# A change to a kernel

A Trainium2 kernel in raw Bass. Each change is traced through the code before it is run; then its result is given, and at the end why.

## The inputs

From the reference program:

~~~python
D_MODEL = 1024
BATCH = 1
SEQ = 512
DEPTH = 1
EPS = 1e-5
GLA_HEADS = 4
GLA_DK = 128
GLA_DV = 256
GLA_RANK = 16
GLA_TAU = 16.0
GLA_CHUNK = 64
GLA_QK_DIM = GLA_HEADS * GLA_DK
GLA_V_DIM = GLA_HEADS * GLA_DV
SSD_DINNER = 2 * D_MODEL
SSD_HEADDIM = 64
SSD_HEADS = SSD_DINNER // SSD_HEADDIM
SSD_GROUPS = 4
SSD_HPG = SSD_HEADS // SSD_GROUPS
SSD_STATE = 128
SSD_CONV = 4
SSD_CONV_PAD = (1, 2)
SSD_CHUNK = 64
SSD_BC_DIM = SSD_GROUPS * SSD_STATE
SSD_CONV_DIM = SSD_DINNER + 2 * SSD_BC_DIM
N_EXPERTS = 32
TOP_K = 4
D_FF = D_MODEL
SWIGLU_LIMIT = 7.0
SWIGLU_ALPHA = 1.702
MOE_BLOCK = 128
IN_WIDTHS = (GLA_QK_DIM, GLA_QK_DIM, GLA_V_DIM, GLA_V_DIM, GLA_RANK, GLA_RANK,
             SSD_DINNER, SSD_CONV_DIM, 2 * SSD_HEADS, D_MODEL, D_MODEL)
D_IN_PROJ = sum(IN_WIDTHS)
kernel_name = 'hybrid_gla_ssd_moe_block'
_drawn_inputs = setup_inputs
def setup_inputs(seed: int = 0) -> dict:
    key = jax.random.key(seed)
    ks = iter(jax.random.split(key, 32))
    nrm = lambda shape, scale: jax.random.normal(next(ks), shape, jnp.float32) * scale
    gain = lambda shape: 1.0 + nrm(shape, 0.02)
    L = DEPTH
    u = jax.random.uniform(next(ks), (2, L, SSD_HEADS), jnp.float32)
    dt0 = jnp.exp(u * (math.log(0.1) - math.log(0.001)) + math.log(0.001))
    dt_bias = dt0 + jnp.log(-jnp.expm1(-dt0))
    a_log = jnp.log(jax.random.uniform(next(ks), (2, L, SSD_HEADS), jnp.float32, 1.0, 16.0))
    return {
        'x': nrm((BATCH, SEQ, D_MODEL), 1.0),
        'norm_mix_g': gain((L, D_MODEL)),
        'w_in': nrm((L, D_MODEL, D_IN_PROJ), D_MODEL ** -0.5),
        'gla_fw2_f': nrm((L, GLA_RANK, GLA_QK_DIM), GLA_RANK ** -0.5),
        'gla_fb_f': nrm((L, GLA_QK_DIM), 0.1),
        'gla_fw2_b': nrm((L, GLA_RANK, GLA_QK_DIM), GLA_RANK ** -0.5),
        'gla_fb_b': nrm((L, GLA_QK_DIM), 0.1),
        'gla_norm_g': gain((L, GLA_DV)),
        'conv_w': nrm((L, SSD_CONV, SSD_CONV_DIM), SSD_CONV ** -0.5),
        'conv_b': nrm((L, SSD_CONV_DIM), 0.02),
        'dt_bias_f': dt_bias[0],
        'dt_bias_b': dt_bias[1],
        'a_log_f': a_log[0],
        'a_log_b': a_log[1],
        'ssd_d': 1.0 + nrm((L, SSD_HEADS), 0.1),
        'ssd_norm_g': gain((L, SSD_DINNER)),
        'w_up_gla': nrm((L, GLA_V_DIM, D_MODEL), GLA_V_DIM ** -0.5),
        'w_up_ssd': nrm((L, SSD_DINNER, D_MODEL), SSD_DINNER ** -0.5),
        'w_out': nrm((L, D_MODEL, D_MODEL), D_MODEL ** -0.5),
        'norm_ffn_g': gain((L, D_MODEL)),
        'w_router': nrm((L, D_MODEL, N_EXPERTS), D_MODEL ** -0.5),
        'b_router': nrm((L, N_EXPERTS), 0.01),
        'w1': nrm((L, N_EXPERTS, D_MODEL, 2 * D_FF), D_MODEL ** -0.5),
        'b1': nrm((L, N_EXPERTS, 2 * D_FF), 0.01),
        'w2': nrm((L, N_EXPERTS, D_FF, D_MODEL), D_FF ** -0.5),
        'b2': nrm((L, N_EXPERTS, D_MODEL), 0.01),
        'norm_final_g': gain((D_MODEL,)),
    }
def setup_inputs(seed=0):
    import zlib
    import numpy as np
    out = dict(_drawn_inputs(seed))
    spreads = {}
    factors = {'gla_norm_g': 2.956, 'b1': 8.0, 'b2': 8.0, 'norm_final_g': 2.845}
    for name, (base, spread) in spreads.items():
        noise = np.random.default_rng([zlib.crc32(name.encode()), seed]).standard_normal(out[name].shape)
        drawn = base * np.exp(spread * noise) if base else spread * noise
        out[name] = jnp.asarray(drawn.astype(out[name].dtype))
    for name, factor in factors.items():
        out[name] = (out[name] * factor).astype(out[name].dtype)
    return out
~~~

## The kernel

This version passes the check below. Parts that the changes do not touch are left out, as marked.

~~~python
import numpy as np
from contextlib import ExitStack
import concourse.bass as bass
from concourse import mybir
F32 = mybir.dt.float32
I32 = mybir.dt.int32
F32R = mybir.dt.float32r
U32 = mybir.dt.uint32
ACT = mybir.ActivationFunctionType
ALU = mybir.AluOpType
AX = mybir.AxisListType
P = 128
SEQ = 512
D = 1024
NT = SEQ // P
NK = D // P
EPS = 1e-5
HEADS, DK, DV, RANK, TAU = 4, 128, 256, 16, 16.0
CH = 64
NCH = SEQ // CH
DIN, HD, SH, GR, NS = 2048, 64, 32, 4, 128
HPG = SH // GR
GW = DIN // GR
TAPS = 4
NCT = (DIN + 2 * GR * NS) // P
# ... lines 26 to 35 left out
NE, TOPK, DFF = 32, 4, 1024
# ... lines 37 to 46 left out
KG = P // CH
R_MIX, R_FFN, R_SSD, R_GLA, R_FBF, R_FBB = 0, 8, 16, 32, 34, 38
N_PAR = 42
N_HEAD = (0, 8, 12, 20)
# ... lines 51 to 54 left out
RAWS, SPLIT = 3, 4
# ... lines 56 to 70 left out
def build(nc, x, norm_mix_g, w_in, fw2_f, fb_f, fw2_b, fb_b, gla_norm_g, conv_w, conv_b, dt_bias_f,
          dt_bias_b, a_log_f, a_log_b, ssd_d, ssd_norm_g, w_up_gla, w_up_ssd, w_out, norm_ffn_g,
          w_router, b_router, w1, b1, w2, b2, norm_final_g, out):
    with ExitStack() as ctx:
# ... lines 75 to 81 left out
        ps = ctx.enter_context(nc.psum_tensor("ps", [P, 8, 512], F32))
        cum_d = nc.dram_tensor("cum_rows", (NT, GR, 2, HPG, P), F32).ap()
# ... lines 84 to 87 left out
        ident = sb("ident", P)
# ... lines 89 to 92 left out
        par = sb("par", N_PAR)
        conv_par = sb("conv_par", (TAPS + 1) * NCT)
        consts = sb("consts", 3 * 64 + SH + NE)
        dtb_bc = consts[:, 0:64]
# ... lines 97 to 99 left out
        stat = sb("stat", 64)
# ... lines 101 to 103 left out
        def at(name, off, cols, dt=F32):
# ... lines 105 to 107 left out
        xh, xl = (a[:, :].rearrange("p (k t) -> p k t", k=NK) for a in (xn_hi, xn_lo))
        raw_t = at("unit_raw", AT_RAW, RAWS * D)
        u_high, u_low = at("unit_high", AT_HI, SPLIT * D, F32R), at("unit_low", AT_LO, SPLIT * D, F32R)
        T = at("temps", AT_T, N_ARENA - AT_T)
# ... lines 112 to 159 left out
        raw_in = [sem(f"raw_in{i}") for i in range(RAWS)]
# ... lines 161 to 163 left out
        pc_taken = sem("pc_taken")
        def load(sp, n):
            if n >= RAWS:
                sp.wait_ge(u_lo, n - RAWS + 1)
            w, col, row = sources[n]
            sp.dma_start(raw(n).rearrange("p (k n) -> p k n", k=NK),
                         w[row:row + D, col:col + P].rearrange("(k p) n -> p k n", p=P)).then_inc(raw_in[n % RAWS], 16)
        def split_high(act, n):
            act.wait_ge(raw_in[n % RAWS], 16 * (n // RAWS + 1))
            if N_OUT <= n < N_OUT + 4:
                act.wait_ge(pc_ready, N_UG)
                dst = w0_hi[:, slot_cols(n)]
            else:
                if n >= N_OUT + 4:
                    act.wait_ge(pc_ready, n - 8 + 1)
                elif n >= SPLIT:
                    act.wait_ge(pc_ready, last_piece(n - SPLIT) + 1)
                dst = u_high[:, slot_cols(n)]
            nc.scalar.activation(dst, raw(n), ACT.Copy).then_inc(u_hi, 1)
        def split_low(v, n):
            v.wait_ge(u_hi, n + 1)
            h, l = (w0_hi, w0_lo) if N_OUT <= n < N_OUT + 4 else (u_high, u_low)
            nc.vector.tensor_tensor(l[:, slot_cols(n)], raw(n), h[:, slot_cols(n)].bitcast(F32), ALU.subtract).then_inc(u_lo, 1)
        def three(dst, still, moving, first=True, last=True):
# ... lines 188 to 191 left out
        def tokens(t):
            return slice(t * P, (t + 1) * P)
        def piece(pe, n):
            pe.wait_ge(u_lo, last_unit(n) + 1)
            if n >= 2:
                pe.wait_ge(pc_taken, n - 1)
            t = pieces[n][2]
            for k in range(NK):
                if quad_of(n) is None:
                    still, moving = (unit_high(n)[:, k, :], unit_low(n)[:, k, :]), (xh[:, k, :], xl[:, k, :])
                else:
                    still, moving = (xh[:, k, tokens(t)], xl[:, k, tokens(t)]), (four(u_high, k), four(u_low, k))
                last = three(ps[:, n % 2, :], still, moving, k == 0, k == NK - 1)
            last.then_inc(pc_ready, 1)
        def piece_take(act, n):
            kind, i, j = pieces[n]
            act.wait_ge(pc_ready, n + 1)
# ... lines 209 to 224 stand in the diff
                op = nc.scalar.activation((z_odd if i % 2 else z_even)[:, j, :], src, ACT.Silu)
            elif kind == "x":
                if i:
                    act.wait_ge(cv_taps, 18 * i)
                op = nc.scalar.activation(x_raw[:, j, 1:1 + SEQ], src, ACT.Copy)
# ... lines 230 to 238 left out
            op.then_inc(pc_taken, 1)
        x_in = [sem(f"x_in{t}") for t in range(NT)]
        par_in = sem("par_in")
        bc_in = sem("bc_in")
        small_in = sem("small_in")
        fw_in = sem("fw_in")
        zeroed = sem("zeroed")
# ... lines 246 to 248 left out
        par_ok = sem("par_ok")
        x_sq = sem("x_sq")
        x_ms = sem("x_ms")
        x_sc = sem("x_sc")
        xT_ps = sem("xT_ps")
        xT_hi = sem("xT_hi")
        xT_lo = sem("xT_lo")
# ... lines 256 to 258 left out
        small_a = sem("small_a")
        dtT_ps = sem("dtT_ps")
        gate_ps = sem("gate_ps")
        gate_a = sem("gate_a")
        gate_z = sem("gate_z")
        gate_ls = sem("gate_ls")
        dta_ok = sem("dta_ok")
        cum_ps = sem("cum_ps")
        cum_v = sem("cum_v")
        scan_ok = sem("scan_ok")
        dt_a = sem("dt_a")
        dt_v = sem("dt_v")
        cumT_out = sem("cumT_out")
        g_diff = sem("g_diff")
        g_exp = sem("g_exp")
        g_dec = sem("g_dec")
        g_qk = sem("g_qk")
# ... lines 276 to 280 left out
        st_ok = sem("st_ok")
        o_ps = sem("o_ps")
# ... lines 283 to 300 left out
        lsB = T[:, 0:4096]
        xw3 = T[:, 0:NT * D].rearrange("p (t d) -> p t d", t=NT)
        after_raws = used[0]
        cumg = take(2 * HEADS * SEQ)
        qk0, r0, v0 = take(2 * SEQ), take(2 * SEQ), take(NT * 2 * DV)
        at_lsA = used[0]
        qk1, r1, v1 = take(2 * SEQ), take(2 * SEQ), take(NT * 2 * DV)
        lsA = T[:, at_lsA:at_lsA + 4096]
        qk_w = [[a[:, 0:SEQ], a[:, SEQ:2 * SEQ]] for a in (qk0, qk1)]
        r_w = [a.rearrange("p (j t) -> p j t", j=2) for a in (r0, r1)]
# ... lines 311 to 313 left out
        QS, KS, QI, KD, OFF = range(5)
        g_e = [[take(SEQ) for _ in range(5)] for _ in range(2)]
# ... lines 316 to 321 left out
        dec = take(2 * NT).rearrange("p (d t) -> p d t", d=2)
# ... lines 323 to 327 left out
        reset = take(SEQ)
        wS3 = T[:, at_ge:at_ge + NK * P].rearrange("p (k n) -> p k n", k=NK)
        ws_raw = T[:, at_ge:at_ge + NK * P]
        ws_high, ws_low = (at(n, AT_T + at_ge + i * D, D, F32R) for i, n in ((1, "ws_high"), (2, "ws_low")))
        junk = T[:, at_ge + 3 * D:at_ge + 4 * D]
        lr_T, fw2 = T[:, at_gd:at_gd + SEQ], T[:, at_gd + SEQ:at_gd + 2 * SEQ]
        dt_T = T[:, at_gd + 2 * SEQ:at_gd + 3 * SEQ]
        par_rows = T[:, at_gd + 3 * SEQ:at_gd + 3 * SEQ + 2 * P]
# ... lines 336 to 343 stand in the diff
        def by_chunk(ap):
            return ap.rearrange("p (c i) -> p c i", i=CH)
        def by_tile(ap):
            return ap.rearrange("p (t i) -> p t i", t=NT)
        def by_half(ap):
            return ap.rearrange("p (t u i) -> p t u i", t=NT, u=KG)
# ... lines 350 to 355 left out
        def takes(act, ns):
            for n in ns:
                piece_take(act, n)
                a = quad_of(n)
                if a is None:
                    split_high(act, n + SPLIT)
                elif n == a + 3:
                    for u in range(4):
                        split_high(act, a + SPLIT + u)
        def gla_pe(pe, h):
# ... lines 366 to 368 left out
            def transposes(d):
                pe.wait_ge(g_qk, h * 12 + 6 * d + 1)
# ... lines 371 to 374 left out
                for t in range(NT):
                    last = nc.tensor.transpose(ps[:, 3, t * P:(t + 1) * P], g_e[d][KD][:, t * P:(t + 1) * P], ident[:])
                last.then_inc(kd_ps, 1)
            transposes(0)
# ... lines 379 to 384 stand in the diff
                    i = slice(c * CH, (c + 1) * CH)
                    nc.tensor.matmul(ps[half_rows(c % KG), 2, to:to + CH], g_e[d][KS][:, i], g_e[d][QS][:, i], start=True, stop=True)
                for t in range(NT):
                    off = by_half(g_e[d][OFF])[:, t]
                    last = nc.tensor.matmul(off_at(d)[:, t, :], off[:, d, :], off[:, 1 - d, :], start=True, stop=True)
            last.then_inc(s_ps, 1)
            for n in at_step["score"]:
                piece(pe, n)
            transposes(1)
            for n in at_step["kd"]:
                piece(pe, n)
            pe.wait_ge(s_sel, h * 5 + 5)
            pe.wait_ge(pc_taken, N_HEAD[h - h % 2] + 6)
            if h:
                pe.wait_ge(o_v, h * 6)
            vs = slice((h % 2) * DV, (h % 2 + 1) * DV)
# ... lines 401 to 408 stand in the diff
                    if s:
                        pe.wait_ge(st_ok, h * 6 + 2 * (s - 1) + d + 1)
                        last = nc.tensor.matmul(o_at(t), g_e[d][QI][:, tokens(t)], g_st[d],
# ... lines 412 to 417 left out
            last.then_inc(o_ps, 1)
            for n in at_step["end"]:
                piece(pe, n)
            pe.wait_ge(o_v, h * 6 + 6)
            for j in range(2):
                for t in range(NT):
                    last = nc.tensor.transpose(ps[:, 3 - j, t * P:(t + 1) * P], o_n[:, t, j * P:(j + 1) * P], ident[:])
                last.then_inc(oT_ps, 1)
        def gla_exps(act, h, d):
            at_b = h * SEQ + d * HEADS * SEQ
            if h:
                act.wait_ge(o_ps, h)
            nc.scalar.activation(g_e[d][QI], cumg[:, at_b:at_b + SEQ], ACT.Exp, scale=1.0 / TAU).then_inc(g_exp, 1)
            act.wait_ge(g_diff, h * 8 + 4 * d + 4)
            nc.scalar.activation(g_e[d][KD], g_e[d][KD], ACT.Exp, scale=1.0 / TAU).then_inc(g_exp, 1)
            nc.scalar.activation(g_e[d][KS], g_e[d][QS], ACT.Exp, scale=-1.0 / TAU).then_inc(g_exp, 1)
            act.wait_ge(g_exp, h * 10 + 5 * d + 3)
            nc.scalar.activation(g_e[d][QS], g_e[d][QS], ACT.Exp, scale=1.0 / TAU).then_inc(g_exp, 1)
# ... lines 436 to 445 stand in the diff
                nc.scalar.activation(kd_n[:, d], ps[:, 3, :].rearrange("p (t n) -> p t n", t=NT), ACT.Copy).then_inc(kd_ok, 1)
            keep_kd(0)
            takes(act, at_step["score"])
            keep_kd(1)
            takes(act, at_step["kd"])
            if h == 0:
                dt_exps(act)
            takes(act, at_step[0])
            takes(act, at_step[1])
            act.wait_ge(o_ps, h + 1)
            for t in range(NT):
                if t or h:
                    act.wait_ge(o_sq, h * 5 + t)
                nc.scalar.activation(o_junk, ps[:, 4 + t // 2, (t % 2) * DV:(t % 2 + 1) * DV], ACT.Square,
# ... lines 460 to 465 stand in the diff
                takes(act, at_step["end"][:-1])
                split_high(act, at_step["end"][-1] + SPLIT)
                piece_take(act, at_step["end"][-1])
            if h:
                act.wait_ge(o_out, 32 * h)
# ... lines 471 to 511 stand in the diff
            if h:
                v.wait_ge(s_sel, h * 5)
            nc.vector.copy_predicated(s_m, gmask.bitcast(U32), ps[:, 2, :]).then_inc(s_sel, 1)
            for u in range(KG):
# ... lines 516 to 518 left out
            for u in range(KG):
                rows = half_rows(u)
                both = s_m[rows, :].rearrange("p (d t i) -> p d t i", d=2, t=NT)
                nc.vector.tensor_tensor(s_w[rows, :, rows], both[:, 0], both[:, 1], ALU.add).then_inc(s_sel, 1)
            for n in splits["scan"]:
                split_low(v, n)
            for s in range(NT - 1):
                for d in range(2):
                    t = (s, NT - 1 - s)[d]
                    v.wait_ge(st_ps, h * 6 + 2 * s + d + 1)
                    if s == 0:
                        if h:
                            v.wait_ge(st_ok, h * 6)
                        nc.vector.tensor_copy(g_st[d], ps[:, 6 + d, 0:DV]).then_inc(st_ok, 1)
                    else:
                        v.wait_ge(st_ok, h * 6 + 2 * (s - 1) + d + 1)
                        nc.vector.scalar_tensor_tensor(g_st[d], g_st[d], dec[:, d, t:t + 1], ps[:, 6 + d, 0:DV],
                                                       ALU.mult, ALU.add).then_inc(st_ok, 1)
# ... lines 537 to 541 left out
            if h == 0:
                v.wait_ge(dt_a, 7)
                nc.vector.tensor_tensor(dend_n, dend_n, dt_n, ALU.mult).then_inc(cum_v, 1)
                nc.vector.tensor_tensor(cum_n, cum_n, l_, ALU.subtract).then_inc(cum_v, 1)
                v.wait_ge(cum_v, 6)
                v.wait_ge(cumT_out, 16 * 8)
            v.wait_ge(o_sq, h * 5 + 4)
            nc.vector.tensor_scalar(stat[:, 20:24], stat[:, 16:20], 1.0 / DV, EPS, ALU.mult, ALU.add).then_inc(o_v, 1)
            v.wait_ge(o_sq, h * 5 + 5)
            nc.vector.reciprocal(stat[:, 28:32], stat[:, 24:28]).then_inc(o_v, 1)
            v.wait_ge(o_v, h * 6 + 2)
            for t in range(NT):
                nc.vector.tensor_scalar(o_n[:, t, :], ps[:, 4 + t // 2, (t % 2) * DV:(t % 2 + 1) * DV],
# ... lines 555 to 561 stand in the diff
                    v.wait_ge(o_hi_ok, h * 2)
                    v.wait_ge(o_lo_ok, h * 2)
                nc.vector.scalar_tensor_tensor(oT_w[:, j, :], ps[:, 3 - j, :], par[:, R_GLA + j:R_GLA + j + 1], r_w[h % 2][:, j, :],
# ... lines 565 to 567 left out
            if h == HEADS - 1:
                split_low(v, N_GROUP[1] + 3)
            for j in range(2):
                v.wait_ge(o_hi_ok, h * 2 + j + 1)
                nc.vector.tensor_tensor(o_lo[:, j * SEQ:(j + 1) * SEQ], oT_w[:, j, :], o_hi[:, j * SEQ:(j + 1) * SEQ].bitcast(F32),
                                        ALU.subtract).then_inc(o_lo_ok, 1)
# ... lines 574 to 578 left out
        def dt_exps(act):
            act.wait_ge(cum_v, 3)
            nc.scalar.activation(ecum_n, cum_n, ACT.Exp).then_inc(dt_a, 1)
            nc.scalar.activation(dend_n, s_, ACT.Exp).then_inc(dt_a, 1)
            nc.scalar.activation(etot_n, tot_, ACT.Exp).then_inc(dt_a, 1)
# ... lines 584 to 596 stand in the diff
                load(sp, n)
            sp.dma_start(fw2[0:RANK, :], fw2_f).then_inc(fw_in, 16)
            sp.dma_start(fw2[32:32 + RANK, :], fw2_b).then_inc(fw_in, 16)
# ... lines 600 to 606 stand in the diff
                for g in range(GR):
# ... lines 608 to 614 stand in the diff
                if h == HEADS - 2:
                    sp.wait_ge(cumT_out, 16 * 8)
                    load_cum(sp, 0, 3)
                    load_cum(sp, 0, 2)
                    sp.wait_ge(g_diff, 8 * HEADS)
                    sp.wait_ge(g_exp, 10 * (HEADS - 1) + 6)
                    load_cum(sp, 0, 0)
                    load_cum(sp, 0, 1)
        def gla_gpsimd(pool):
            nc.gpsimd.memset(ones[:], 1.0).then_inc(zeroed, 1)
# ... lines 625 to 631 stand in the diff
                                    pattern=[[1, P]], channel_multiplier=-1).then_inc(masks, 1)
            nc.gpsimd.affine_select(out=high[:], in_=ones[:], compare_op=ALU.is_ge, fill=0.0, base=0,
                                    pattern=[[-1, P]], channel_multiplier=1).then_inc(masks, 1)
# ... lines 635 to 688 stand in the diff
            v.wait_ge(par_T, 1)
# ... lines 690 to 717 stand in the diff
                    to = (2 * h + d) * SEQ
                    nc.vector.tensor_scalar(lsA[:, to:to + SEQ], ps[:, (4, 2)[h % 2] + d, :],
# ... lines 720 to 737 stand in the diff
            nc.vector.scalar_tensor_tensor(dt_n, u_, -1.0, e_, ALU.add, ALU.subtract).then_inc(dt_v, 1)
# ... lines 739 to 744 stand in the diff
            v.wait_ge(dt_v, 7)
            nc.vector.scalar_tensor_tensor(dt_n, z_, 0.0, dt_n, ALU.max, ALU.add).then_inc(dt_v, 1)
# ... lines 747 to 767 stand in the diff
            nc.vector.tensor_copy(tot_, ps[:, 7, 0:256].rearrange("p (t h) -> p t h", t=NT)).then_inc(cum_v, 1)
            v.wait_ge(cum_v, 2)
# ... lines 770 to 777 stand in the diff
            for h in range(HEADS):
                gla_dve(v, h)
        def gla_tensor(pe):
            pe.wait_ge(par_in, 16 * 8)
            pe.wait_ge(masks, 1)
# ... lines 783 to 809 stand in the diff
                    last = nc.tensor.matmul(ps[:, (4, 2)[h % 2] + d, :], fw2[r, h * DK:(h + 1) * DK], lr_T[r, :], start=True, stop=True)
# ... lines 811 to 821 stand in the diff
            for t in range(NT):
                for d, m in ((0, low), (1, high)):
                    c0 = t * 64 + d * SH
                    last = nc.tensor.matmul(ps[:, 6, c0:c0 + SH], m[:], a_[:, t, d * SH:(d + 1) * SH], start=True, stop=True)
            last.then_inc(cum_ps, 1)
# ... lines 827 to 838 stand in the diff
        cv_first = sem("cv_first")
# ... lines 840 to 888 left out
        def head_cols(i, t, g, d):
            first = i * NT * 64 + t * 64 + d * SH + g * HPG
# ... lines 891 to 900 left out
        def ssd_pe(pe, g):
# ... lines 902 to 904 left out
            for i in range(5):
# ... lines 906 to 913 left out
                for c in range(4):
                    src = xcT[:, c, tokens(i)] if i < 4 else xcT[:, 4, tokens(c)]
# ... lines 916 to 935 left out
            for s in range(NT):
                for d in range(2):
                    t = step_tiles(s)[d]
                    if s:
# ... lines 940 to 944 left out
                        nc.tensor.matmul(ps[:, 2 + d, :], xcT[:, 5, tokens(t)], s_st[d], start=True, stop=True).then_inc(in_ps, 1)
# ... lines 946 to 960 left out
        def ssd_act(act, g):
            n0 = next_pieces(g)
            def silu(c):
                act.wait_ge(cv_taps, g * 18 + 3 * c + 3)
                nc.scalar.activation(xcT[:, c, :], xcT[:, c, :], ACT.Silu).then_inc(cv_silu, 1)
            def keep_x(i):
# ... lines 967 to 971 left out
                dst = x_n[:, i, :] if i < 4 else b_n.rearrange("p t n -> p (t n)")
                nc.scalar.activation(dst, ps[:, 2 + i % 2, :], ACT.Copy).then_inc(xn_ok, 1)
# ... lines 974 to 988 left out
            for c in range(CTG):
                if g and c == 4:
                    act.wait_ge(in_ps, g * 6)
                nc.scalar.activation(xcT[:, c, :], x_raw[:, c, 1:1 + SEQ], ACT.Identity, scale=cvp[:, 1, c:c + 1],
                                     bias=cvp[:, TAPS, c:c + 1]).then_inc(cv_first, 1)
# ... lines 994 to 1034 left out
        def load_cum(sp, g, t):
            if g:
                sp.wait_ge(yi_ps, 4 * (g - 1) + t + 1)
            src = cum_d.rearrange("t g d h i -> t (g d h i)")[t:t + 1, g * 2 * HPG * P:(g + 1) * 2 * HPG * P]
# ... lines 1039 to 1082 left out
        def ssd_dve(v, g):
# ... lines 1084 to 1117 left out
            def to_end(s):
                for d in range(2):
# ... lines 1120 to 1124 left out
                    dst = (x_e if s else in_w)[d]
# ... lines 1126 to 1297 left out
        def load_up(sp, it, u, to):
            src = w1.rearrange("e k n -> (e k) n")[bass.ds(it % NE * D + u * P, P), :]
            sp.dma_start(slot(to, 1)[:, 0, :], src).then_inc(exp_w[to], 16)
        def load_down(sp, it, u, to):
            src = w2.rearrange("e k n -> (e k) n")[bass.ds(it % NE * DFF + u * 2 * P, 2 * P), :]
# ... lines 1303 to 1374 left out
        chosen, before, e_all, g_dense = (take_b(NT * NE).rearrange("p (t e) -> p t e", t=NT) for _ in range(4))
# ... lines 1376 to 1686 left out
        def experts_sync(sp):
# ... lines 1688 to 1698 left out
            end = after_last(sp)
# ... lines 1700 to 1706 left out
        def experts_gpsimd(pool):
            for it in range(4):
                gather_pool(pool, it, it % 2)
            end = after_last(pool)
# ... lines 1711 to 2128 left out
~~~

## The check

Each version is built for the chip and then run in the instruction-level simulator with its race detector on. The run must end, and the outputs must be finite and agree with the reference within bounds. A version can fail by a data race, a semaphore race, a deadlock, NaN or inf, wrong values, a read of memory that it has not written, or a refusal by the build. The simulator fills memory that was never written with NaN and refuses most reads of bytes that still belong to an earlier tile.

## Change 1, to the kernel above

~~~diff
--- before.py
+++ after.py
@@ -209,16 +209,20 @@
             src = ps[:, n % 2, :]
             if kind in ("q", "k"):
                 if i == 1 and kind == "q":
-                    act.wait_ge(scan_ok, 4 + 2 * HEADS)
+                    act.wait_ge(scan_ok, 4 + 2)
                 if i >= 2:
                     act.wait_ge(g_qk, 12 * (i - 1))
                 op = nc.scalar.activation(qk_w[i % 2]["qk".index(kind)], src, ACT.Copy, scale=DK ** -0.5 if kind == "q" else 1.0)
             elif kind == "v":
+                if i == 1:
+                    act.wait_ge(scan_ok, 4 + 2 * HEADS)
                 op = nc.scalar.activation(v_w[i][:, j, :], src, ACT.Copy)
             elif kind == "r":
                 if i >= 2:
                     act.wait_ge(oT_ok, 2 * (i - 1))
-                op = nc.scalar.activation(r_w[i % 2][:, j, :], src, ACT.Silu)
+                if i == 1:
+                    act.wait_ge(scan_ok, 4 + 4)
+                op = nc.scalar.activation(r_w[i % 2][:, j, :], src, ACT.Silu if i else ACT.Copy)
             elif kind == "z":
                 if i > 1:
                     act.wait_ge(yz_ok, 4 * (i - 1))
@@ -336,8 +340,9 @@
         z_, e_, u_, r_, l_, a_, tot_, s_ = (T[:, at_o + i * NT * 64:at_o + (i + 1) * NT * 64].rearrange("p (t h) -> p t h", t=NT)
                                             for i in range(8))
         cum_T = T[:, at_o + 8 * NT * 64:at_o + 8 * NT * 64 + SEQ]
+        XT_BANK = (6, 7, 4, 5, 2, 3, 0, 1)
         LAST, MID, EDGE = (P - 1, 0), (CH // 2, CH // 2 - 1), (CH - 1, CH)
-        HEAD_PIECES = ({"start": (8, 9), "score": (), "kd": (), 0: (), 1: (10,), "end": (11,)},
+        HEAD_PIECES = ({"start": (), "score": (6,), "kd": (7,), 0: (8,), 1: (9,), "end": (10, 11)},
                        {"start": (12, 13), "score": (14,), "kd": (15,), 0: (16,), 1: (17,), "end": (18, 19)},
                        {"start": (20, 21), "score": (), "kd": (), 0: (), 1: (22,), "end": (23,)},
                        {"start": (24, 25), "score": (26,), "kd": (27,), 0: (28,), 1: (29,), "end": (30, 31, 32, 33)})
@@ -379,6 +384,8 @@
             pe.wait_ge(g_qk, h * 12 + 12)
             if h:
                 pe.wait_ge(st_ok, h * 6)
+            else:
+                pe.wait_ge(cum_v, 4)
             for d in range(2):
                 for c in range(NCH):
                     to = d * 4 * CH + (c // KG) * CH
@@ -401,8 +408,6 @@
             for t in range(NT):
                 nc.tensor.matmul(o_at(t), s_w[:, t, :], v_w[h // 2][:, t, vs], start=t % 2 == 0, stop=False, skip_group_check=True)
             pe.wait_ge(kd_ok, h * 2 + 2)
-            if h == 0:
-                pe.wait_ge(cum_v, 4)
             for s in range(NT):
                 for d in range(2):
                     t = (s, NT - 1 - s)[d]
@@ -436,10 +441,9 @@
             nc.scalar.activation(g_e[d][OFF], g_e[d][OFF], ACT.Exp, scale=1.0 / TAU).then_inc(g_exp, 1)
         def gla_act(act, h):
             at_step = HEAD_PIECES[h]
-            gla_exps(act, h, 0)
-            gla_exps(act, h, 1)
-            if h == 0:
-                takes(act, (6, 7))
+            if h:
+                gla_exps(act, h, 0)
+                gla_exps(act, h, 1)
             takes(act, at_step["start"])
             def keep_kd(d):
                 act.wait_ge(kd_ps, h * 2 + d + 1)
@@ -460,6 +464,9 @@
                                      accum_out=stat[:, 16 + t:17 + t]).then_inc(o_sq, 1)
             act.wait_ge(o_v, h * 6 + 1)
             nc.scalar.activation(stat[:, 24:28], stat[:, 20:24], ACT.Sqrt).then_inc(o_sq, 1)
+            if h == 0:
+                act.wait_ge(pc_taken, 8)
+                nc.scalar.activation(r0, r0, ACT.Silu).then_inc(gate_a, 1)
             if h < HEADS - 1:
                 takes(act, at_step["end"])
             else:
@@ -471,41 +478,49 @@
             for j in range(2):
                 act.wait_ge(oT_ok, h * 2 + j + 1)
                 nc.scalar.activation(o_hi[:, j * SEQ:(j + 1) * SEQ], oT_w[:, j, :], ACT.Copy).then_inc(o_hi_ok, 1)
-        HEAD_SPLITS = ({"d0": (), "d1": (10, 11), "scan": (12, 13), "loop": (), "after": (14,), "o": (15,)},
+        HEAD_SPLITS = ({"d0": (), "d1": (6, 7), "scan": (8, 9), "loop": (10,), "after": (11, 12, 13), "o": (14, 15)},
                        {"d0": (), "d1": (16, 17), "scan": (), "loop": (), "after": (18, 19), "o": (20, 21)},
                        {"d0": (22,), "d1": (23,), "scan": (24, 25), "loop": (), "after": (26,), "o": (27,)},
                        {"d0": (), "d1": (), "scan": (28,), "loop": (29,), "after": (30, 31), "o": (32, 33, 34, 35, 36)})
+        def gla_differences(v, h, d):
+            at_b = h * SEQ + d * HEADS * SEQ
+            b = cumg[:, at_b:at_b + SEQ]
+            if h:
+                v.wait_ge(o_ps, h)
+            else:
+                v.wait_ge(scan_ok, 4 + 2)
+            last = by_tile(b)[:, :, LAST[d]:LAST[d] + 1].broadcast_to([P, NT, P])
+            nc.vector.tensor_tensor(by_tile(g_e[d][KD]), last, by_tile(b), ALU.subtract).then_inc(g_diff, 1)
+            mid = by_chunk(b)[:, :, MID[d]:MID[d] + 1].broadcast_to([P, NCH, CH])
+            nc.vector.tensor_tensor(by_chunk(g_e[d][QS]), by_chunk(b), mid, ALU.subtract).then_inc(g_diff, 1)
+            edge = by_tile(b)[:, :, EDGE[d]:EDGE[d] + 1].broadcast_to([P, NT, CH])
+            off, b4 = by_half(g_e[d][OFF]), by_half(b)
+            nc.vector.tensor_tensor(off[:, :, d, :], edge, b4[:, :, d, :], ALU.subtract).then_inc(g_diff, 1)
+            nc.vector.tensor_tensor(off[:, :, 1 - d, :], b4[:, :, 1 - d, :], edge, ALU.subtract).then_inc(g_diff, 1)
+        def gla_decayed(v, h, d):
+            v.wait_ge(g_exp, h * 10 + 5 * d + 2)
+            if h:
+                v.wait_ge(st_ok, h * 6)
+            nc.vector.tensor_copy(dec[:, d, :].unsqueeze(2), by_tile(g_e[d][QI])[:, :, LAST[d]:LAST[d] + 1]).then_inc(g_dec, 1)
+            q, k = qk_w[h % 2]
+            nc.vector.tensor_tensor(g_e[d][KD], g_e[d][KD], k, ALU.mult).then_inc(g_qk, 1)
+            v.wait_ge(g_dec, h * 2 + d + 1)
+            nc.vector.tensor_tensor(g_e[d][QI], g_e[d][QI], q, ALU.mult).then_inc(g_qk, 1)
+            v.wait_ge(g_exp, h * 10 + 5 * d + 5)
+            nc.vector.tensor_tensor(g_e[d][KS], g_e[d][KS], k, ALU.mult).then_inc(g_qk, 1)
+            nc.vector.tensor_tensor(g_e[d][QS], g_e[d][QS], q, ALU.mult).then_inc(g_qk, 1)
+            off = by_half(g_e[d][OFF])
+            nc.vector.tensor_tensor(off[:, :, d, :], off[:, :, d, :], by_half(k)[:, :, d, :], ALU.mult).then_inc(g_qk, 1)
+            nc.vector.tensor_tensor(off[:, :, 1 - d, :], off[:, :, 1 - d, :], by_half(q)[:, :, 1 - d, :], ALU.mult).then_inc(g_qk, 1)
         def gla_dve(v, h):
             splits = HEAD_SPLITS[h]
+            if h:
+                gla_differences(v, h, 0)
+                gla_differences(v, h, 1)
+                v.wait_ge(pc_taken, N_HEAD[h] + 2)
             for d in range(2):
-                at_b = h * SEQ + d * HEADS * SEQ
-                b = cumg[:, at_b:at_b + SEQ]
                 if h:
-                    v.wait_ge(o_ps, h)
-                last = by_tile(b)[:, :, LAST[d]:LAST[d] + 1].broadcast_to([P, NT, P])
-                nc.vector.tensor_tensor(by_tile(g_e[d][KD]), last, by_tile(b), ALU.subtract).then_inc(g_diff, 1)
-                mid = by_chunk(b)[:, :, MID[d]:MID[d] + 1].broadcast_to([P, NCH, CH])
-                nc.vector.tensor_tensor(by_chunk(g_e[d][QS]), by_chunk(b), mid, ALU.subtract).then_inc(g_diff, 1)
-                edge = by_tile(b)[:, :, EDGE[d]:EDGE[d] + 1].broadcast_to([P, NT, CH])
-                off, b4 = by_half(g_e[d][OFF]), by_half(b)
-                nc.vector.tensor_tensor(off[:, :, d, :], edge, b4[:, :, d, :], ALU.subtract).then_inc(g_diff, 1)
-                nc.vector.tensor_tensor(off[:, :, 1 - d, :], b4[:, :, 1 - d, :], edge, ALU.subtract).then_inc(g_diff, 1)
-            v.wait_ge(pc_taken, N_HEAD[h] + 2)
-            for d in range(2):
-                v.wait_ge(g_exp, h * 10 + 5 * d + 2)
-                if h:
-                    v.wait_ge(st_ok, h * 6)
-                nc.vector.tensor_copy(dec[:, d, :].unsqueeze(2), by_tile(g_e[d][QI])[:, :, LAST[d]:LAST[d] + 1]).then_inc(g_dec, 1)
-                q, k = qk_w[h % 2]
-                nc.vector.tensor_tensor(g_e[d][KD], g_e[d][KD], k, ALU.mult).then_inc(g_qk, 1)
-                v.wait_ge(g_dec, h * 2 + d + 1)
-                nc.vector.tensor_tensor(g_e[d][QI], g_e[d][QI], q, ALU.mult).then_inc(g_qk, 1)
-                v.wait_ge(g_exp, h * 10 + 5 * d + 5)
-                nc.vector.tensor_tensor(g_e[d][KS], g_e[d][KS], k, ALU.mult).then_inc(g_qk, 1)
-                nc.vector.tensor_tensor(g_e[d][QS], g_e[d][QS], q, ALU.mult).then_inc(g_qk, 1)
-                off = by_half(g_e[d][OFF])
-                nc.vector.tensor_tensor(off[:, :, d, :], off[:, :, d, :], by_half(k)[:, :, d, :], ALU.mult).then_inc(g_qk, 1)
-                nc.vector.tensor_tensor(off[:, :, 1 - d, :], off[:, :, 1 - d, :], by_half(q)[:, :, 1 - d, :], ALU.mult).then_inc(g_qk, 1)
+                    gla_decayed(v, h, d)
                 for n in splits[f"d{d}"]:
                     split_low(v, n)
             v.wait_ge(s_ps, h + 1)
@@ -555,7 +570,10 @@
                                         stat[:, 28 + t:29 + t], None, ALU.mult).then_inc(o_v, 1)
             for n in splits["o"]:
                 split_low(v, n)
-            v.wait_ge(pc_taken, N_HEAD[h] + (8 if h % 2 == 0 else 4))
+            if h:
+                v.wait_ge(pc_taken, N_HEAD[h] + (8 if h % 2 == 0 else 4))
+            else:
+                v.wait_ge(gate_a, 7)
             for j in range(2):
                 v.wait_ge(oT_ps, h * 2 + j + 1)
                 if h:
@@ -584,13 +602,7 @@
         def gla_sync(sp):
             for t in range(NT):
                 sp.dma_start(xw3[:, t, :], x[t * P:(t + 1) * P, :]).then_inc(x_in[t], 16)
-            pr = par_rows
-            for row, src, n in ((R_MIX, norm_mix_g, 8), (R_FFN, norm_ffn_g, 8), (R_SSD, ssd_norm_g, 16),
-                                (R_GLA, gla_norm_g, 2), (R_FBF, fb_f, 4), (R_FBB, fb_b, 4)):
-                sp.dma_start(pr[row:row + n, 0:P], src.rearrange("(n c) -> n c", c=P)).then_inc(par_in, 16)
-            sp.dma_start(pr[0:TAPS * NCT, P:2 * P], conv_w.rearrange("k (n c) -> (k n) c", c=P)).then_inc(par_in, 16)
-            sp.dma_start(pr[TAPS * NCT:(TAPS + 1) * NCT, P:2 * P], conv_b.rearrange("(n c) -> n c", c=P)).then_inc(par_in, 16)
-            sp.wait_ge(zeroed, 4)
+            sp.wait_ge(zeroed, 5)
             for c0, n, dst in ((CLF, RANK, 0), (CLB, RANK, 32), (CDT, 64, 64)):
                 sp.dma_start(wS3[:, :, dst:dst + n], w_in[:, c0:c0 + n].rearrange("(k p) n -> p k n", p=P)).then_inc(small_in, 16)
             for n in range(RAWS):
@@ -600,7 +612,7 @@
             for dst, src in ((dtb_bc[:, 0:SH], dt_bias_f), (dtb_bc[:, SH:64], dt_bias_b), (neg_a[:, 0:SH], a_log_f),
                              (neg_a[:, SH:64], a_log_b), (d_bc, ssd_d), (br_bc, b_router)):
                 sp.dma_start(dst, src.rearrange("(a n) -> a n", a=1).broadcast_to([P, src.shape[0]])).then_inc(bc_in, 16)
-            for n in range(RAWS, 11):
+            for n in range(RAWS, 9):
                 load(sp, n)
             sp.wait_ge(cum_v, 4)
             for d in range(2):
@@ -608,7 +620,7 @@
                     r0 = d * SH + g * HPG
                     sp.dma_start(cum_d[:, g, d, :, :].rearrange("t h i -> h t i"),
                                  cum_T[r0:r0 + HPG, :].rearrange("h (t i) -> h t i", t=NT)).then_inc(cumT_out, 16)
-            for h, first, end in ((0, 11, 19), (1, 19, 25), (2, 25, 31), (3, 31, 38)):
+            for h, first, end in ((0, 9, 19), (1, 19, 25), (2, 25, 31), (3, 31, 38)):
                 for n in range(first, end):
                     load(sp, n)
                 store_o(sp, h)
@@ -625,7 +637,8 @@
             nc.gpsimd.memset(ident[:], 0.0).then_inc(zeroed, 1)
             nc.gpsimd.memset(reset, 1.0).then_inc(zeroed, 1)
             nc.gpsimd.memset(wS3[:, :, 0:64], 0.0).then_inc(zeroed, 1)
-            pool.wait_ge(zeroed, 4)
+            nc.gpsimd.memset(stat[:, 62:63], EPS).then_inc(zeroed, 1)
+            pool.wait_ge(zeroed, 5)
             nc.gpsimd.affine_select(out=ident[:], in_=ident[:], compare_op=ALU.not_equal, fill=1.0, base=0,
                                     pattern=[[-1, P]], channel_multiplier=1).then_inc(masks, 1)
             nc.gpsimd.affine_select(out=low[:], in_=ones[:], compare_op=ALU.is_ge, fill=0.0, base=0,
@@ -635,54 +648,62 @@
             nc.gpsimd.affine_select(out=below[:], in_=ones[:], compare_op=ALU.is_ge, fill=0.0, base=-1,
                                     pattern=[[1, P]], channel_multiplier=-1).then_inc(masks, 1)
             nc.gpsimd.memset(reset.rearrange("p (t i) -> p t i", t=NT)[:, :, 0:1], 0.0).then_inc(masks, 1)
+        def half(b):
+            return slice(b * 4 * SEQ, (b + 1) * 4 * SEQ)
         def gla_scalar(act):
+            pr = par_rows
+            for row, src, n in ((R_MIX, norm_mix_g, 8), (R_FFN, norm_ffn_g, 8), (R_SSD, ssd_norm_g, 16),
+                                (R_GLA, gla_norm_g, 2), (R_FBF, fb_f, 4), (R_FBB, fb_b, 4)):
+                act.dma_start(pr[row:row + n, 0:P], src.rearrange("(n c) -> n c", c=P)).then_inc(par_in, 16)
+            act.dma_start(pr[0:TAPS * NCT, P:2 * P], conv_w.rearrange("k (n c) -> (k n) c", c=P)).then_inc(par_in, 16)
+            act.dma_start(pr[TAPS * NCT:(TAPS + 1) * NCT, P:2 * P], conv_b.rearrange("(n c) -> n c", c=P)).then_inc(par_in, 16)
+            act.wait_ge(zeroed, 5)
+            nc.scalar.activation(stat[:, 63:64], stat[:, 62:63], ACT.Sqrt).then_inc(x_sq, 1)
             for t in range(NT):
                 act.wait_ge(x_in[t], 16)
-                if t:
-                    act.wait_ge(x_sq, t)
+                act.wait_ge(x_sq, 2 * t + 1)
                 nc.scalar.activation(junk, xw3[:, t, :], ACT.Square, accum_out=stat[:, t:t + 1]).then_inc(x_sq, 1)
-            act.wait_ge(x_ms, 1)
-            nc.scalar.activation(stat[:, 8:8 + NT], stat[:, 4:4 + NT], ACT.Sqrt).then_inc(x_sq, 1)
+                act.wait_ge(x_sq, 2 * t + 2)
+                nc.scalar.activation(stat[:, 8 + t:9 + t], stat[:, t:t + 1], ACT.Sqrt, scale=1.0 / D, bias=stat[:, 62:63]).then_inc(x_sq, 1)
             act.wait_ge(small_in, 48)
-            act.wait_ge(zeroed, 4)
             nc.scalar.activation(ws_high[:, :], ws_raw, ACT.Copy).then_inc(ws_hi, 1)
-            split_high(act, 0)
-            split_high(act, 1)
             act.wait_ge(par_ok, 2)
             for c in range(NK):
                 act.wait_ge(xT_ps, c + 1)
-                nc.scalar.activation(xh[:, c, :], ps[:, 2 + c % 2, :], ACT.Copy, scale=par[:, R_MIX + c:R_MIX + c + 1]).then_inc(xT_hi, 1)
-            split_high(act, 2)
+                nc.scalar.activation(xh[:, c, :], ps[:, XT_BANK[c], :], ACT.Copy, scale=par[:, R_MIX + c:R_MIX + c + 1]).then_inc(xT_hi, 1)
+            split_high(act, 0)
             act.wait_ge(small_ps, 1)
             nc.scalar.activation(lr_T[0:48, :], ps[0:48, 6, :], ACT.Copy).then_inc(small_a, 1)
             nc.scalar.activation(dt_T[64:128, :], ps[64:128, 6, :], ACT.Copy).then_inc(small_a, 1)
-            split_high(act, 3)
-            takes(act, (0,))
-            for b in range(2):
-                half = slice(b * 4 * SEQ, (b + 1) * 4 * SEQ)
-                act.wait_ge(gate_z, 4 * (b + 1))
-                nc.scalar.activation(lsB[:, half], lsA[:, half], ACT.Abs).then_inc(gate_a, 1)
-                if b == 0:
-                    takes(act, (1,))
+            split_high(act, 1)
+            split_high(act, 2)
+            act.wait_ge(gate_z, 4)
+            nc.scalar.activation(lsB[:, half(0)], lsA[:, half(0)], ACT.Abs).then_inc(gate_a, 1)
+            act.wait_ge(gate_a, 1)
+            nc.scalar.activation(lsB[:, half(0)], lsB[:, half(0)], ACT.Exp, scale=-1.0).then_inc(gate_a, 1)
             act.wait_ge(bc_in, 16 * 6)
             nc.scalar.activation(neg_a, neg_a, ACT.Exp).then_inc(dt_a, 1)
             act.wait_ge(dt_v, 2)
             nc.scalar.activation(e_, e_, ACT.Exp, scale=-1.0).then_inc(dt_a, 1)
-            for b in range(2):
-                half = slice(b * 4 * SEQ, (b + 1) * 4 * SEQ)
-                act.wait_ge(gate_a, b + 1)
-                nc.scalar.activation(lsB[:, half], lsB[:, half], ACT.Exp, scale=-1.0).then_inc(gate_a, 1)
-            takes(act, (2,))
+            split_high(act, 3)
+            takes(act, (0,))
+            act.wait_ge(gate_a, 2)
+            nc.scalar.activation(lsB[:, half(0)], lsB[:, half(0)], ACT.Ln, bias=1.0).then_inc(gate_a, 1)
             act.wait_ge(dt_v, 3)
             nc.scalar.activation(l_, u_, ACT.Ln).then_inc(dt_a, 1)
-            for b in range(2):
-                half = slice(b * 4 * SEQ, (b + 1) * 4 * SEQ)
-                act.wait_ge(gate_a, 2 + b + 1)
-                nc.scalar.activation(lsB[:, half], lsB[:, half], ACT.Ln, bias=1.0).then_inc(gate_a, 1)
-            takes(act, (3,))
+            takes(act, (1,))
+            act.wait_ge(gate_z, 8)
+            nc.scalar.activation(lsB[:, half(1)], lsA[:, half(1)], ACT.Abs).then_inc(gate_a, 1)
+            gla_exps(act, 0, 0)
+            gla_exps(act, 0, 1)
+            act.wait_ge(gate_a, 4)
+            nc.scalar.activation(lsB[:, half(1)], lsB[:, half(1)], ACT.Exp, scale=-1.0).then_inc(gate_a, 1)
+            takes(act, (2,))
+            act.wait_ge(gate_a, 5)
+            nc.scalar.activation(lsB[:, half(1)], lsB[:, half(1)], ACT.Ln, bias=1.0).then_inc(gate_a, 1)
             act.wait_ge(dt_v, 9)
             nc.scalar.activation(l_, r_, ACT.Ln).then_inc(dt_a, 1)
-            takes(act, (4, 5))
+            takes(act, (3, 4, 5))
             for h in range(HEADS):
                 gla_act(act, h)
         def gla_vector(v):
@@ -690,28 +711,18 @@
             nc.vector.tensor_copy(par[:, :], ps[:, 4, 0:N_PAR]).then_inc(par_ok, 1)
             v.wait_ge(par_T, 2)
             nc.vector.tensor_copy(conv_par[:, :], ps[:, 5, 0:(TAPS + 1) * NCT]).then_inc(par_ok, 1)
-            v.wait_ge(x_sq, NT)
-            nc.vector.tensor_scalar(stat[:, 4:4 + NT], stat[:, 0:NT], 1.0 / D, EPS, ALU.mult, ALU.add).then_inc(x_ms, 1)
-            v.wait_ge(x_sq, NT + 1)
-            nc.vector.reciprocal(stat[:, 12:12 + NT], stat[:, 8:8 + NT]).then_inc(x_ms, 1)
-            v.wait_ge(x_ms, 2)
-            for t in range(NT):
+            for t in range(NT):
+                v.wait_ge(x_sq, 2 * t + 3)
+                nc.vector.reciprocal(stat[:, 12 + t:13 + t], stat[:, 8 + t:9 + t]).then_inc(x_ms, 1)
+                v.wait_ge(x_ms, t + 1)
                 nc.vector.tensor_scalar(xw3[:, t, :], xw3[:, t, :], stat[:, 12 + t:13 + t], None, ALU.mult).then_inc(x_sc, 1)
             v.wait_ge(ws_hi, 1)
             nc.vector.tensor_tensor(ws_low[:, :], ws_raw, ws_high[:, :].bitcast(F32), ALU.subtract).then_inc(ws_lo, 1)
             for c in range(NK):
                 v.wait_ge(xT_hi, c + 1)
-                nc.vector.scalar_tensor_tensor(xl[:, c, :], ps[:, 2 + c % 2, :], par[:, R_MIX + c:R_MIX + c + 1], xh[:, c, :].bitcast(F32),
+                nc.vector.scalar_tensor_tensor(xl[:, c, :], ps[:, XT_BANK[c], :], par[:, R_MIX + c:R_MIX + c + 1], xh[:, c, :].bitcast(F32),
                                                ALU.mult, ALU.subtract).then_inc(xT_lo, 1)
             split_low(v, 0)
-            split_low(v, 1)
-            split_low(v, 2)
-            v.wait_ge(dtT_ps, 1)
-            v.wait_ge(bc_in, 16 * 6)
-            dt_raw = ps[:, 7, 0:256].rearrange("p (t h) -> p t h", t=NT)
-            nc.vector.tensor_tensor(z_, dt_raw, dtb_bc.unsqueeze(1).broadcast_to([P, NT, 64]), ALU.add).then_inc(dt_v, 1)
-            v.wait_ge(dt_v, 1)
-            nc.vector.scalar_tensor_tensor(e_, z_, -1.0, z_, ALU.mult, ALU.max).then_inc(dt_v, 1)
             def gate_in(h):
                 v.wait_ge(gate_ps, h + 1)
                 for d in range(2):
@@ -720,18 +731,24 @@
                                             par[:, R_FBF + 4 * d + h:R_FBF + 4 * d + h + 1], None, ALU.add).then_inc(gate_z, 1)
             gate_in(0)
             gate_in(1)
-            split_low(v, 3)
-            split_low(v, 4)
-            gate_in(2)
-            gate_in(3)
+            split_low(v, 1)
+            split_low(v, 2)
             v.wait_ge(masks, 5)
-            for half in range(KG):
-                q = slice(half * CH, (half + 1) * CH)
+            for half_ in range(KG):
+                q = slice(half_ * CH, (half_ + 1) * CH)
                 for d, m in ((0, low), (1, high)):
                     nc.vector.tensor_copy(gmask[q, :].rearrange("p (d t i) -> p d t i", d=2, t=NT)[:, d],
                                           m[q, q].unsqueeze(1).broadcast_to([CH, NT, CH])).then_inc(scan_ok, 1)
             nc.vector.memset(s_m, 0.0).then_inc(pads, 1)
-            split_low(v, 5)
+            v.wait_ge(dtT_ps, 1)
+            v.wait_ge(bc_in, 16 * 6)
+            dt_raw = ps[:, 7, 0:256].rearrange("p (t h) -> p t h", t=NT)
+            nc.vector.tensor_tensor(z_, dt_raw, dtb_bc.unsqueeze(1).broadcast_to([P, NT, 64]), ALU.add).then_inc(dt_v, 1)
+            v.wait_ge(dt_v, 1)
+            nc.vector.scalar_tensor_tensor(e_, z_, -1.0, z_, ALU.mult, ALU.max).then_inc(dt_v, 1)
+            gate_in(2)
+            gate_in(3)
+            split_low(v, 3)
             v.wait_ge(dt_a, 2)
             nc.vector.tensor_scalar(u_, e_, 1.0, None, ALU.add).then_inc(dt_v, 1)
             v.wait_ge(dt_v, 3)
@@ -739,6 +756,24 @@
             nc.vector.reciprocal(r_, u_).then_inc(dt_v, 1)
             v.wait_ge(dt_v, 5)
             nc.vector.tensor_tensor(dt_n, dt_n, r_, ALU.mult).then_inc(dt_v, 1)
+            def log_sigmoid(b):
+                v.wait_ge(gate_a, 3 * b + 3)
+                nc.vector.scalar_tensor_tensor(lsA[:, half(b)], lsA[:, half(b)], 0.0, lsB[:, half(b)], ALU.min, ALU.subtract).then_inc(gate_ls, 1)
+                v.wait_ge(gate_ls, b + 1)
+            def scans(h):
+                for d in range(2):
+                    to = (2 * h + d) * SEQ
+                    at_b = h * SEQ + d * HEADS * SEQ
+                    src, dst = lsA[:, to:to + SEQ], cumg[:, at_b:at_b + SEQ]
+                    if d:
+                        src, dst = src[:, ::-1], dst[:, ::-1]
+                    nc.vector.tensor_tensor_scan(dst, reset, src, 0.0, ALU.mult, ALU.add).then_inc(scan_ok, 1)
+            split_low(v, 4)
+            log_sigmoid(0)
+            scans(0)
+            split_low(v, 5)
+            gla_differences(v, 0, 0)
+            gla_differences(v, 0, 1)
             v.wait_ge(dt_v, 6)
             v.wait_ge(dt_a, 3)
             nc.vector.tensor_tensor(dt_n, l_, dt_n, ALU.subtract).then_inc(dt_v, 1)
@@ -747,21 +782,10 @@
             v.wait_ge(dt_v, 8)
             nc.vector.scalar_tensor_tensor(a_, dt_n, -1.0, neg_a.unsqueeze(1).broadcast_to([P, NT, 64]), ALU.mult, ALU.mult).then_inc(dta_ok, 1)
             nc.vector.tensor_scalar(r_, dt_n, LEAST, None, ALU.max).then_inc(dt_v, 1)
-            for b in range(2):
-                half = slice(b * 4 * SEQ, (b + 1) * 4 * SEQ)
-                v.wait_ge(gate_a, 4 + b + 1)
-                nc.vector.scalar_tensor_tensor(lsA[:, half], lsA[:, half], 0.0, lsB[:, half], ALU.min, ALU.subtract).then_inc(gate_ls, 1)
-                v.wait_ge(gate_ls, b + 1)
-                for h in (2 * b, 2 * b + 1):
-                    for d in range(2):
-                        to = (2 * h + d) * SEQ
-                        at_b = h * SEQ + d * HEADS * SEQ
-                        src, dst = lsA[:, to:to + SEQ], cumg[:, at_b:at_b + SEQ]
-                        if d:
-                            src, dst = src[:, ::-1], dst[:, ::-1]
-                        nc.vector.tensor_tensor_scan(dst, reset, src, 0.0, ALU.mult, ALU.add).then_inc(scan_ok, 1)
-            split_low(v, 6)
-            split_low(v, 7)
+            v.wait_ge(pc_taken, 2)
+            gla_decayed(v, 0, 0)
+            gla_decayed(v, 0, 1)
+            scans(1)
             v.wait_ge(cum_ps, 1)
             nc.vector.tensor_copy(cum_n, ps[:, 6, 0:256].rearrange("p (t h) -> p t h", t=NT)).then_inc(cum_v, 1)
             v.wait_ge(cum_ps, 2)
@@ -770,8 +794,9 @@
             nc.vector.tensor_tensor(s_, tot_, cum_n, ALU.subtract).then_inc(cum_v, 1)
             v.wait_ge(cum_ps, 3)
             nc.vector.tensor_copy(cum_T[0:64, :], ps[0:64, 6, :]).then_inc(cum_v, 1)
-            split_low(v, 8)
-            split_low(v, 9)
+            log_sigmoid(1)
+            scans(2)
+            scans(3)
             nc.vector.memset(x_raw[:, :, 0:1], 0.0).then_inc(pads, 1)
             nc.vector.memset(x_raw[:, :, 1 + SEQ:WID], 0.0).then_inc(pads, 1)
             v.wait_ge(pads, 3)
@@ -783,27 +808,23 @@
             nc.tensor.transpose(ps[:, 4, 0:N_PAR], par_rows[0:N_PAR, 0:P], ident[0:N_PAR, 0:N_PAR]).then_inc(par_T, 1)
             nr = (TAPS + 1) * NCT
             nc.tensor.transpose(ps[:, 5, 0:nr], par_rows[0:nr, P:2 * P], ident[0:nr, 0:nr]).then_inc(par_T, 1)
-            for c in range(NK):
-                if c >= 2:
-                    pe.wait_ge(xT_lo, c - 1)
-                for t in range(NT):
-                    if c == 0:
-                        pe.wait_ge(x_sc, t + 1)
-                    last = nc.tensor.transpose(ps[:, 2 + c % 2, t * P:(t + 1) * P], xw3[:, t, c * P:(c + 1) * P], ident[:])
-                last.then_inc(xT_ps, 1)
+            for t in range(NT):
+                pe.wait_ge(x_sc, t + 1)
+                if t == 0:
+                    pe.wait_ge(par_ok, 2)
+                for c in range(NK):
+                    last = nc.tensor.transpose(ps[:, XT_BANK[c], tokens(t)], xw3[:, t, c * P:(c + 1) * P], ident[:])
+                    if t == NT - 1:
+                        last.then_inc(xT_ps, 1)
             pe.wait_ge(ws_lo, 1)
             for k in range(NK):
                 pe.wait_ge(xT_lo, k + 1)
                 sh, sl = (a[:, k * P:(k + 1) * P] for a in (ws_high, ws_low))
                 last = three(ps[:, 6, :], (sh, sl), (xh[:, k, :], xl[:, k, :]), k == 0, k == NK - 1)
             last.then_inc(small_ps, 1)
-            piece(pe, 0)
-            pe.wait_ge(small_a, 2)
-            for t in range(NT):
-                last = nc.tensor.transpose(ps[:, 7, t * 64:(t + 1) * 64], dt_T[64:128, t * P:(t + 1) * P], ident[64:128, 64:128])
-            last.then_inc(dtT_ps, 1)
+            pe.wait_ge(xT_lo, NK)
+            pe.wait_ge(small_a, 1)
             pe.wait_ge(fw_in, 32)
-            pe.wait_ge(par_ok, 2)
             def gate_mm(h):
                 for d in range(2):
                     r = slice(32 * d, 32 * d + RANK)
@@ -811,11 +832,15 @@
                 last.then_inc(gate_ps, 1)
             gate_mm(0)
             gate_mm(1)
-            piece(pe, 1)
+            piece(pe, 0)
+            pe.wait_ge(small_a, 2)
+            for t in range(NT):
+                last = nc.tensor.transpose(ps[:, 7, t * 64:(t + 1) * 64], dt_T[64:128, t * P:(t + 1) * P], ident[64:128, 64:128])
+            last.then_inc(dtT_ps, 1)
             for h in (2, 3):
                 pe.wait_ge(gate_z, 2 * (h - 1))
                 gate_mm(h)
-            for n in range(2, 6):
+            for n in range(1, 4):
                 piece(pe, n)
             pe.wait_ge(dta_ok, 1)
             pe.wait_ge(dt_v, 1)
@@ -827,12 +852,12 @@
             for t in range(NT):
                 last = nc.tensor.matmul(ps[:, 7, t * 64:(t + 1) * 64], ones[:], a_[:, t, :], start=True, stop=True)
             last.then_inc(cum_ps, 1)
-            piece(pe, 6)
+            piece(pe, 4)
             pe.wait_ge(cum_v, 1)
             for t in range(NT):
                 last = nc.tensor.transpose(ps[0:64, 6, t * P:(t + 1) * P], cum_n[:, t, :], ident[:])
             last.then_inc(cum_ps, 1)
-            piece(pe, 7)
+            piece(pe, 5)
             for h in range(HEADS):
                 gla_pe(pe, h)
         cv_par = sem("cv_par")
~~~

### Trace

1. The diff, hunk by hunk.
- piece_take: the q wait drops to scan_ok 6. New waits: v at i=1 for 12, r at i=1 for 8. r0 is copied raw first.
- New XT_BANK. HEAD_PIECES[0] is redistributed.
- gla_pe: the cum_v 4 wait moves ahead of the scores, h=0 only.
- gla_act: gla_exps for h=0 leaves, and a late Silu of r0 with a gate_a increment is added.
- HEAD_SPLITS[0] changes. gla_differences and gla_decayed are split out, and gla_dve uses them for h>0.
- The DVE r wait becomes gate_a 7 for h=0.
- gla_sync: the parameter DMAs move to the ACT queue, zeroed becomes 5, loads end at 9.
- gla_gpsimd: an EPS memset into stat[:,62:63].
- gla_scalar: per-tile Sqrt, halves of the log-sigmoid reordered, gla_exps(0, ·) moved before takes(2).
- gla_vector: per-tile reciprocal, gmask/s_m earlier, scans split, head-0 work interleaved.
- gla_tensor: transposes t-outer over eight banks, and pieces and gates reordered.

2. lsA and its aliases. lsA starts at at_lsA with 4096 columns; qk1 takes 1024, r1 1024 and v1 4·2·256 = 2048. Scan source (2h+d)·512: h=0 is 0..1023 (qk1), h=1 is 1024..2047 (r1), h=2,3 are 2048..4095 (v1). gmask gives scan_ok 4; scans(0), (1), (2) and (3) bring 6, 8, 10 and 12. The new waits 6, 8 and 12 fit exactly.

3. RMS statistics. x_sq: the warm-up Sqrt gives 1, tile t Square gives 2t+2, Sqrt gives 2t+3. DVE waits `2 * t + 3` (3, 5, 7, 9). stat[:,62] is written by the fifth zeroed increment, and ACT waits for zeroed 5. The scale 1/D and bias EPS reproduce the old mean plus EPS. x_ms waits are t+1. This part holds.

4. PSUM in the transposes. t=0 waits x_sc 1 and par_ok 2, so the parameter copies out of banks 4 and 5 are finished. For t=3, column c increments xT_ps to c+1 while PE goes on into XT_BANK[c+1], a different bank. The small matmul in bank 6 waits xT_lo 1, the last reader of XT_BANK[0]=6. Gates on banks 4, 5, 2, 3 and piece 0 on bank 0 come after xT_lo 8. dt transposes in bank 7 also follow. gate_mm(2) waits gate_z 2 and gate_mm(3) gate_z 4, the readers of those banks. No bank conflict appears here.

5. Gate counts. ACT gives gate_a 1, 2, 3 (half 0: Abs, Exp, Ln), 4, 5, 6 (half 1), then 7 for r0's Silu. log_sigmoid(b) waits 3b+3 = 3 and 6; DVE waits 7 before r_w. The Silu waits pc_taken 8, and takes(6), (7) precede it in program order. These agree.

6. Could the new order deadlock before head 0? SP load(3) needs u_lo 1, given by split_low(0). PE piece(0) needs u_lo 1, then dtT_ps. DVE split_low(1), (2) need split_high(1), (2), which ACT issues after small_a. ACT waits gate_z 4, then dt_v 2, and DVE gives dt_v 2 without anything later from ACT. split_low(3) follows ACT's split_high(3). split_low(4) and (5) follow takes(0) and takes(1). piece(4) needs pc_taken 3, from takes(2). takes(5) calls split_high(9), whose load needs u_lo 7, given by split_low(6) in head 0's "d1"; u_hi 7 comes from takes(2). No cycle shows in the printed lines.

7. Head-0 exponentials. gla_exps is unchanged: `if h: act.wait_ge(o_ps, h)` and then at once `nc.scalar.activation(g_e[d][QI], cumg[:, at_b:at_b + SEQ], ACT.Exp, ...)`. For h=0, d=0 there is no wait in it before the read of cumg[:, 0:512]. The writer is DVE's `tensor_tensor_scan(dst, reset, src, ...)` in scans(0), with scan_ok 5. What orders ACT behind it?
 - ACT's waits before the call include gate_a 1 and 2 (its own), dt_v 2 and 3, takes(0), takes(1), gate_z 8.
 - dt_v 3 is the u_ increment on DVE, which stands before log_sigmoid(0).
 - gate_z 8 ends gate_in(3), also before it.
 - piece_take(0) and (1) need pc_ready 1 and 2; piece(1) needs u_lo 2, split_low(1), which is earlier still.
 - split_high(4) and (5) need raw loads 4 and 5, hence u_lo 2 and 3, from split_low(1) and (2). All precede the scans.
 None carries scan_ok 5 to ACT.

8. Was it ordered before the change? ACT called takes(4, 5) first. That ran split_high(9), with raw load 9 waiting u_lo 9-3+1 = 7. split_low(6) stood after all scans on DVE. The chain DVE → SP load → ACT supplied the order silently. Moving gla_exps ahead of takes(2) removes it. The next wait, `act.wait_ge(g_diff, ... 4)`, comes only after the QI activation, so it protects KD, KS and the d=1 call but not the first read.

9. Is a semaphore needed between them? The Trainium skill's architecture page says engines run in parallel and synchronize only through semaphores, and that unsynced access is a real hazard. ACT can have passed the 2048-column Abs while DVE is still in log_sigmoid(0) or the scan. If the read comes first, the bytes are not the cumulative sum either, so bad values could follow; the missing ordering exists on every timing.

10. Remaining places. gla_differences(0, ·) waits scan_ok 6, and gla_decayed(0, ·) waits pc_taken 2 plus g_exp 2 and 5, then 7 and 10, all met. `memset(s_m, 0.0)` and gmask now run before gate matmuls 2 and 3 and the dt transposes. Whether s_m shares bytes with lr_T, fw2 or dt_T at at_gd is in lines left out, so it stays open. The cum_v 4 wait before the scores protects bank 6, and comes earlier than before.

11. Weighing. Counts, banks and progress hold as far as printed. The first and certain fault is the unordered read of cumg[:, 0:512] by ACT against the DVE scan of head 0, forward direction. A NaN or wrong value from the same read is possible but depends on timing, so the race detector should speak first.

Verdict before the run: it fails with a data race (chance of passing: 4 in 100).

### Result

The version failed with a data race.

~~~text
RaceCondition: Single-core race (core 0)
WRITE(temps_64) without proper synchronization with prior op READ(temps_64) which is Activation instruction #44, but this WRITE is only synchronized with Activation instructions through #39.
Prior Instruction I-6188 : ACT Activation out=[dt.float32@temps_64_set+18968:[[31344, 128], [1, 512]]] in=[dt.float32@temps_64_set+5144:[[31344, 128], [1, 512]], 0, 0.0625, 0] func=ActivationFunctionType.Exp  update:S[g_exp]++1
Current Instruction I-7622 : DVE TensorScalarPtr wait:S[gate_ls]>=1 out=[dt.float32@temps_64_set+5144:[[31344, 128], [1, 512]]] in=[dt.float32@temps_64_set+29984:[[31344, 128], [1, 512]], 0, dt.float32@temps_64_set+13336:[[31344, 128], [1, 512]]] op0=AluOpType.mult reverse0=False op1=AluOpType.add reverse1=False apply_transpose=False is_tensor_scalar_addr=False is_scalar_tensor_tensor=True is_tensor_tensor_scan=True negate_second_output=False  update:S[scan_ok]++1
~~~

## Trying a fix

Trace steps 7 and 8 found it. ACT I-6188 is the QI Exp of `gla_exps(act, 0, 0)`; it read temps offset 5144, `cumg[:, 0:512]`, before DVE scan I-7622 wrote those bytes. A repair must give ACT the scans' `scan_ok` count, 6, before this Exp.

~~~diff
--- before.py
+++ after.py
@@ -433,4 +433,6 @@
             if h:
                 act.wait_ge(o_ps, h)
+            else:
+                act.wait_ge(scan_ok, 4 + 2)
             nc.scalar.activation(g_e[d][QI], cumg[:, at_b:at_b + SEQ], ACT.Exp, scale=1.0 / TAU).then_inc(g_exp, 1)
             act.wait_ge(g_diff, h * 8 + 4 * d + 4)
~~~

Four mask copies and the two scans of `scans(0)` make `scan_ok` 6, so both QI reads follow their writers. No cycle appears: the scans need `gate_a` 3, `dt_a` 2 and `u_hi` 5, all given by ACT before `gla_exps`. Later head-0 work, reordered over regions whose layout is left out, may hold a second race that this one hid, or a wrong value; the printed waits cover what can be followed, so a pass is likelier. Chance of passing: 80 in 100.

The patched version passed the check.

The pass confirms that the added wait closes the reported race and that no second fault shows in this check; the patched version was not run on a chip. It cures the fault. The cause says a repair "must give ACT the scans' `scan_ok` count, 6", but 5 already covers this Exp, as `d=0` is scanned first. The 6 gives up only its overlap with the `d=1` scan. No other printed place needs mending.

## Why change 1 failed

The deciding rule is that an engine's read of another engine's output needs a semaphore that implies the write. The Trainium skill's architecture page says engines run in parallel and synchronize only through semaphores; the printed waits order nothing here, so a chip could be harmed too. Before the change, `takes(act, (4, 5))` stood first, and its load of unit 9 waited for a split issued after the scans.

The trace in hindsight. The verdict before the run was right. Step 7 decided it, by listing ACT's waits before the call and finding none that follows the scan; step 8 found what ordered the pair earlier. Step 6's "u_hi 7 comes from takes(2)" rests on `quad_of`, which is left out. If pieces 2 to 5 form one quad, as the v layout suggests, split_high(6) to (9) all run at piece 5, so u_hi 7 likely comes from takes(5). Step 8 holds under either reading, since split_high(9) still runs at piece 5. The patched version shows that the new order of step 6 does not deadlock. It also settles, for this check, step 10's doubt about s_m sharing bytes with lr_T, fw2 or dt_T. Step 10 overstates one order: the gmask copies and the memset of s_m now stand before `gate_in(2)` and the dt reader on DVE, but no printed wait holds PE's gate matmuls 2 and 3 or its dt transposes behind them.

To carry over. When a consumer is moved earlier on its own engine, list the waits it used to stand behind, including indirect ones such as a load gated by another engine's later step, and find one still implying that its input was written.
